# A change to a kernel

A Trainium2 kernel in raw Bass. Each change is traced through the code before it is run; then its result is given, and at the end why.

## The inputs

From the reference program:

~~~python
D_MODEL = 1024
BATCH = 1
SEQ = 512
DEPTH = 1
CHUNK = 64
N_META = 16
PAD = CHUNK - N_META
A_KDIM = 128
A_HEADS = D_MODEL // A_KDIM
A_FDIM = A_HEADS * A_KDIM
A_WIDTH = D_MODEL // 2
A_VDIM = A_WIDTH // A_HEADS
POOL_WINDOWS = (2, 4, 8, 16)
B_GROUPS = 4
B_WIDTH = D_MODEL // 2
B_GDIM = B_WIDTH // B_GROUPS
N_BRANCH = 2
SPLITS = (A_FDIM, 2 * A_FDIM, 2 * A_FDIM + A_WIDTH, 2 * A_FDIM + 2 * A_WIDTH,
          2 * A_FDIM + 2 * A_WIDTH + B_WIDTH, 2 * A_FDIM + 2 * A_WIDTH + B_WIDTH + D_MODEL)
IN_COLS = 2 * A_FDIM + 2 * A_WIDTH + B_WIDTH + N_BRANCH * D_MODEL
D_FF = ((8 * D_MODEL // 3 + 127) // 128) * 128
CONV_W = 3
EPS = 1e-6
BLOCK_Q = 128
RMS_EPS = 1e-6
MLA_HEADS = 16
MLA_Q_RANK = 256
MLA_KV_RANK = 128
MLA_NOPE_DIM = 64
MLA_ROPE_DIM = 32
MLA_V_DIM = 64
MLA_WIDTH = MLA_HEADS * MLA_V_DIM
MLA_SCALE = 1.0 / math.sqrt(MLA_NOPE_DIM + MLA_ROPE_DIM)
ROPE_THETA = 10000.0
FOX_HEADS = 16
FOX_HEAD_DIM = 64
FOX_WIDTH = FOX_HEADS * FOX_HEAD_DIM
def setup_inputs(seed=0):
    out = dict(first_inputs(seed))
    for name, value in second_inputs(seed + 1).items():
        if name != "x":
            out[name + "_2"] = value
    return out
def setup_inputs(seed=0):
    import zlib
    import numpy as np
    out = dict(_drawn_inputs(seed))
    spreads = {}
    factors = {'b_f': 8.0, 'conv_b': 7.901}
    for name, (base, spread) in spreads.items():
        noise = np.random.default_rng([zlib.crc32(name.encode()), seed]).standard_normal(out[name].shape)
        drawn = base * np.exp(spread * noise) if base else spread * noise
        out[name] = __import__('jax').numpy.asarray(drawn.astype(out[name].dtype))
    for name, factor in factors.items():
        out[name] = (out[name] * factor).astype(out[name].dtype)
    return out
~~~

## The kernel

This version passes the check below. Parts that the changes do not touch are left out, as marked.

~~~python
from contextlib import ExitStack
import numpy as np
import concourse.bass as bass
from concourse import mybir
F32 = mybir.dt.float32
F32R = mybir.dt.float32r
BF16 = mybir.dt.bfloat16
U8 = mybir.dt.uint8
ALU = mybir.AluOpType
ACT = mybir.ActivationFunctionType
AX = mybir.AxisListType
P = 128
D = 1024
KT = D // P
NM = 16
SEQ = 512
# ... lines 17 to 20 left out
D_FF = 2816
FT = D_FF // P
POOL_WINDOWS = (2, 4, 8, 16)
PADC = 16
# ... lines 25 to 30 stand in the diff
QW = NOPE + ROPE
DV = 64
QB = SEQ // P
# ... lines 34 to 74 left out
        self.unit, self.col, self.kt, self.x, self.k0 = unit, col, kt, x, k0
        self.mode, self.slot, self.first, self.last, self.name = mode, slot, first, last, name
class Plan:
    def __init__(self):
        self.units = []
        self.pieces = []
        self.tile = {}
        self.unit_end = []
# ... lines 83 to 98 stand in the diff
            self.tile[name] = [slot, 0, self.uses[slot]]
            self.uses[slot] += 1
# ... lines 101 to 106 stand in the diff
    def two(names, w, col0, x, kt=KT, mode="full"):
# ... lines 108 to 123 left out
    for j in range(2):
# ... lines 125 to 133 stand in the diff
            pl.piece(("pool", g), pl.pool_unit, 128 * g, 1, "pd", slot=(n + 1) % 2, k0=g)
# ... lines 135 to 153 left out
        for i, (k0, kt) in enumerate(((0, 8), (8, 8), (16, 6))):
# ... lines 155 to 163 left out
    for i, name in enumerate((("ckv", 0), ("kpe", 0))):
# ... lines 165 to 173 stand in the diff
    for hd in range(HEADS):
        pl.piece(("mq", hd), pl.uq[hd // 8], 128 * (hd % 8), 2, "cq", "real", slot=0)
# ... lines 176 to 184 left out
    order = [("xq", 0), ("xk", 0)]
    for x in range(1, KT):
        order += [("xq", x), ("xk", x)]
    for kind, x in order:
# ... lines 189 to 204 left out
def build_program(nc: bass.Bass, a, out):
    pl = make_plan()
    NU = len(pl.units)
    ctx = ExitStack()
    with ctx:
        def at(name, shape, dt, offset):
            size = int(np.prod(shape[1:])) * {F32: 4, F32R: 4, BF16: 2, U8: 1}[dt]
            return nc.alloc_sbuf_tensor_at(name, shape, dt, offset=offset), offset + size
        def sem(name):
# ... lines 214 to 228 stand in the diff
        pair1, o = at("pair1", [P, P], F32, o)
# ... lines 230 to 235 left out
        A = (o + 31) // 32 * 32
        B = A + KT * T * 4
        C = B + 2 * KT * T * 4
        hT, _ = at("hT", [P, KT, T], F32, A)
        mix, _ = at("mix", [P, KT, T], F32, A)
        omla, _ = at("omla", [P, KT, SEQ], F32, A)
        zhi, e = at("zhi", [P, KT, T], F32R, B)
        zlo, _ = at("zlo", [P, KT, T], F32R, e)
# ... lines 244 to 260 left out
        AVOFF = e
# ... lines 262 to 265 left out
        og, e = at("og", [P, 4, T], F32, e)
        pin, e = at("pin", [P, 4, T + PADC], F32, e)
# ... lines 268 to 276 left out
        pp = [at(f"pp{i}", [P, T + PADC], F32, GOFF + i * (T + PADC) * 4)[0] for i in range(2)]
# ... lines 278 to 284 stand in the diff
        ga2, _ = at("ga2", [P, 4, T], F32, C)
        ga = lambda k: pin[:, k, 0:T] if k < 4 else ga2[:, k - 4, :]
        oahi, e2 = at("oahi", [P, 4, T], F32R, C + 10240)
        oalo, e2 = at("oalo", [P, 4, T], F32R, e2)
        hT2, _ = at("hT2", [P, KT, T], F32, AVOFF)
# ... lines 290 to 314 left out
        r1, _ = at("r1", [P, SEQ], F32, N0)
        r1l, _ = at("r1l", [P, SEQ], F32, C + 2 * FT * SEQ * 4)
        r2t, _ = at("r2t", [P, SEQ], F32, C + (2 * FT + 1) * SEQ * 4)
        htok, e = at("htok", [P, QB, D], F32, C)
        vtok, e = at("vtok", [P, 5, D], F32, e)
        YOFF = e
# ... lines 321 to 335 left out
        fgt, _ = at("fgt", [64, 2, T], F32, N0)
# ... lines 337 to 347 left out
        e2 = YOFF + 2 * (1344 + 14 * P) * 4
        fq = [at(f"fq{i}", [P, SEQ], F32, e2 + i * SEQ * 4)[0] for i in range(2)]
        fk, e2 = at("fk", [P, T], F32, e2 + 2 * SEQ * 4)
        assert e2 <= MIXOFF
        mtok, _ = at("mtok", [P, QB, D], F32, C + 16384)
        fjunk, _ = at("fjunk", [P, 4, QB, 256], F32, YOFF)
        gpost, _ = at("gpost", [P, D], F32, C + 32768)
# ... lines 355 to 358 left out
        fsum, g12 = small[:, 96:112], small[:, 112:120]
# ... lines 360 to 367 stand in the diff
# ... lines 368 to 382 left out
        spilled, h_back = sem("spilled"), sem("h_back")
        mix_ready, mix2_ready = sem("mix_ready"), sem("mix2_ready")
        mixhi_ready, mixz_ready = sem("mixhi_ready"), sem("mixz_ready")
# ... lines 386 to 422 left out
        mla, fox = Attn("mla_"), Attn("fox_")
# ... lines 424 to 440 left out
        order = [(("v", j), []) for j in range(4)] + [(n, []) for n in (("q", 0), ("q", 1), ("f", 0), ("f", 1))]
        qf_tiles = [[("q", 2 * p), ("q", 2 * p + 1), ("f", 2 * p), ("f", 2 * p + 1)] for p in range(4)]
        beside = (qf_tiles[1] + [("pin", g) for g in range(4)], qf_tiles[2] + [("og", g) for g in range(4)],
                  qf_tiles[3] + [("g", 0, k) for k in range(4)],
                  [("g", 0, k) for k in range(4, 8)] + [("g", 1, k) for k in range(4)])
        for p, tiles in enumerate(beside):
            for i, n in enumerate(tiles):
# ... lines 448 to 452 left out
                order.append((n, steps))
# ... lines 454 to 459 stand in the diff
# ... lines 460 to 479 left out
        def _(sp):
            sp.dma_start(xm[:, :], a["meta_tokens"]).then_inc(x_in, 16)
            for cols in (slice(0, D // 2), slice(D // 2, D)):
# ... lines 483 to 497 stand in the diff
                        dst = raw[s][:, :].rearrange("p (k h c) -> p k h c", k=2, h=8)
                        hs = slice(part[1], part[1] + 8)
                        for k in range(2):
# ... lines 501 to 507 stand in the diff
                        src = a["w_pool"][0].rearrange("g c d -> c g d")
                        dst = raw[s][:, 0:512].rearrange("p (g d) -> p g d", g=4)
                    else:
# ... lines 511 to 517 stand in the diff
            trig_at = next(p.unit for p in pl.pieces if p.name == ("dn", 6)) + 2
            gpost_at = next(p.unit for p in pl.pieces if p.name == ("hy", 1, 6))
# ... lines 520 to 552 left out
                    sp.wait_ge(pe_mark, pl.tile[("dn", 7)][1])
# ... lines 554 to 559 left out
        def _(pool):
# ... lines 561 to 568 left out
# ... lines 569 to 591 stand in the diff
            X = {"z": (zhi, zlo), "ob": (obhi, oblo), "oa": (oahi, oalo), "g": (ghi, glo), "cq": (cqhi, cqlo),
                 "y": (yhi, ylo), "mx": (zhi, zlo)}
            at_piece = [0]
            def gemm_pair(names, x_wait):
                parts = [gemm_steps(name) for name in names]
# ... lines 597 to 599 left out
                for ins in ends:
                    ins.then_inc(pe_mark, 1)
            def gemm(name, x_wait=None):
                step = gemm_steps(name)
                p = pl.pieces[at_piece[0] - 1]
                for k in range(p.kt):
                    if x_wait is not None:
                        pe.wait_ge(x_wait, p.k0 + k + 1)
                    ins = step(k)
                ins.then_inc(pe_mark, 1)
            def gemm_steps(name):
                p = pl.pieces[at_piece[0]]
                assert p.name == name, (p.name, name)
# ... lines 613 to 624 stand in the diff
                        last = p.last and k == p.kt - 1 and w == 1
                        if p.mode == "values":
                            t0, _ = chunk(p.k0)
# ... lines 628 to 852 left out
            tile_freed(pe, ("dn", 6))
            tile_freed(pe, ("dn", 7))
# ... lines 855 to 926 left out
            def attention(A, project, between):
                for h in range(HEADS + 2):
                    project(h)
                    if h < HEADS:
                        scores(A, h, 0)
                        scores(A, h, 1)
                    if h >= 2:
                        weigh(A, h - 2)
                    between(h)
                    for i in range(4):
                        if 1 <= h <= HEADS:
                            turn(A, h - 1, i)
                        if h < HEADS and i < 2:
                            scores(A, h, i + 2)
# ... lines 941 to 973 left out
            def fox_project(h):
                if h == 0:
                    gemm(("xq", 0))
                    gemm(("xk", 0))
                    gemm(("xq", 1))
# ... lines 979 to 982 left out
            pe.wait_ge(acc_free[1], pl.tile[("xv", KT - 1)][2] + 1)
# ... lines 984 to 996 left out
        def _(act):
            steps, table = [0], [None]
            def A_(out_, in_, func, **kw):
                if func in (ACT.Silu, ACT.Sigmoid):
                    table[0] = func
                assert func not in (ACT.Exp, ACT.Ln) or table[0] == "log_exp"
                return nc.scalar.activation(out_, in_, func, **kw)
# ... lines 1004 to 1007 left out
            def tick(ins):
                steps[0] += 1
# ... lines 1010 to 1015 stand in the diff
# ... lines 1016 to 1028 left out
            def norm_hi(n, k):
                act.wait_ge(n.zt_ready, k + 1)
                A_(n.dst(k)[0], n.ztb[k % 2][:, :], ACT.Copy).then_inc(n.zhi_ready, 1)
            for k in range(KT):
                act.wait_ge(h_copied, k + 2)
                norm_sq(norm1, k)
# ... lines 1035 to 1043 stand in the diff
                    log_exp()
# ... lines 1045 to 1076 left out
            for name, hooks in order:
# ... lines 1078 to 1103 left out
                elif kind == "pool":
                    A_(halves(obhi[:, h, :]), src, ACT.Copy, scale=col("pscale", h)).then_inc(obhi_ready, 1)
# ... lines 1106 to 1112 left out
                else:
# ... lines 1114 to 1119 stand in the diff
            log_exp()
            for t in range(4):
# ... lines 1122 to 1127 left out
                act.wait_ge(on_ready, t + 1)
# ... lines 1129 to 1141 stand in the diff
            for k in range(KT):
                norm_hi(norm2, k)
            for j in range(FT // 2):
                for k in (2 * j, 2 * j + 1):
                    tile_done(act, ("u", k))
# ... lines 1147 to 1161 stand in the diff
                A_((qb[k % 2] if k else sumb)[:, :], hT[:, k, NM:T], ACT.Square, scale=col("final", k)).then_inc(fsq, 1)
# ... lines 1163 to 1194 left out
            for k in range(2):
                compressed(k, ("cq", k))
# ... lines 1197 to 1202 stand in the diff
            h_out(4, 5)
# ... lines 1204 to 1215 left out
            tick(A_(f1, f1, ACT.Exp, scale=-1.0))
# ... lines 1217 to 1222 stand in the diff
                    act.wait_ge(mla.s_done, 4 * (x - 1))
                tile_free(A_(halves(kh[x % 2][0:NOPE, :]), acc_full(("mk", x), slice(0, NOPE)), ACT.Copy), ("mk", x))
            def attention(A, project, ahead, after):
                log_exp()
                for h in range(HEADS + 2):
                    project(h)
                    for i in range(4):
                        if h < HEADS:
                            if h >= 2 and i == 0:
                                act.wait_ge(A.g_turned, 4 * (h - 1))
                            act.wait_ge(A.m_ready, 4 * h + i + 1)
                            s = 4 * (h % 2) + i
                            dst = Pm[h % 2][:, ATT_OFF[i]:ATT_OFF[i] + ATT_N[i]]
                            dst = halves(dst) if i == 3 else dst
                            A_(dst, s_view(i), ACT.Exp, bias=negmax[:, s:s + 1],
                               accum_out=rowsum[:, s:s + 1]).then_inc(A.p_exp, 1)
                        if i == 1:
                            ahead(h)
                        if h >= 2 and i == 1:
                            x, r = h - 2, 64 * (h % 2)
                            act.wait_ge(A.o_done, x + 1)
                            A_(omla[r:r + 64, x // 2, :], PS[r:r + 64, 7, :], ACT.Copy).then_inc(A.o_ready, 1)
                        if 1 <= h <= HEADS and i in (1, 3):
                            x, g = h - 1, i - 1
                            act.wait_ge(A.g_turned, 4 * x + g + 1)
                            if x >= 2:
                                act.wait_ge(A.o_done, x - 1)
                            rows, n = (NM, 512) if g == 0 else (P, 384)
                            A_(PT[x % 2][0:rows, G_COL[g]:G_COL[g] + n], PS[0:rows, 2, 0:n], ACT.Copy)\
                                .then_inc(A.pt_a, 1)
                        if i == 2:
                            after(h)
            def mla_project(h):
# ... lines 1256 to 1261 stand in the diff
            attention(mla, mla_project, lambda h: None, mla_after)
            def gated(kind, A, b):
                act.wait_ge(A.o_ready, HEADS)
                for k in range(KT):
                    tile_done(act, (kind, k))
                    if k >= 2:
                        act.wait_ge(ygt, KT * b + k - 1)
# ... lines 1269 to 1274 stand in the diff
                    if k >= 2:
# ... lines 1276 to 1281 stand in the diff
                tile_done(act, ("xv", k))
# ... lines 1283 to 1288 stand in the diff
                    act.wait_ge(fox_lo, 3 * (2 * x - 2))
                tile_free(A_(fq[x % 2][:, :], acc_real(("xq", x)), ACT.Copy, scale=FOX_SCALE), ("xq", x))
            def fk_out(x):
                tile_done(act, ("xk", x))
                if x:
                    act.wait_ge(fox_lo, 3 * 2 * x)
                tile_free(A_(halves(fk[:, :]), acc_full(("xk", x)), ACT.Copy), ("xk", x))
            def split_hi(h):
# ... lines 1297 to 1300 left out
                tile_freed(act, ("xq", h // 2))
                tile_freed(act, ("xk", h // 2))
                q = fq[h // 2 % 2]
                A_(xqa[i][r, :], q[r, :], ACT.Copy).then_inc(fox_hi, 1)
                A_(xka[i][r, :], fk[r, :], ACT.Copy).then_inc(fox_hi, 1)
                A_(xqb[i][r, :], q[r, :], ACT.Copy).then_inc(fox_hi, 1)
                A_(xka[i][o, :], fk[r, :], ACT.Copy).then_inc(fox_hi, 1)
            def fox_project(h):
                if h == 0:
                    act.wait_ge(xv_turned, KT)
# ... lines 1311 to 1317 stand in the diff
            def fox_after(h):
# ... lines 1319 to 1324 left out
            tile_done(act, ("hg", 1, 7))
            for k in range(KT):
                act.wait_ge(mix2_ready, k + 1)
                A_(zhi[:, k, 0:SEQ], mix2[:, k, :], ACT.Copy).then_inc(fmixhi, 1)
            log_exp()
            for j in range(4):
                for i in range(QB):
                    n = ("fin", j, i)
# ... lines 1333 to 1338 stand in the diff
                        tick(A_(v, v, ACT.Ln, scale=1.0 / D, bias=epst))
# ... lines 1340 to 1342 left out
        def _(dve):
            V = nc.vector
            steps = [0]
            def tick(ins):
                steps[0] += 1
# ... lines 1348 to 1353 stand in the diff
                    if k > 1:
# ... lines 1355 to 1395 left out
            def norm_zt(n, k):
                if k == 0:
                    dve.wait_ge(n.rb_ready, 1)
                V.scalar_tensor_tensor(out=n.ztb[k % 2][:, :], in0=n.src(k), scalar=col(n.gain, k),
                                       in1=n.rbb[:, :], op0=ALU.mult, op1=ALU.mult).then_inc(n.zt_ready, 1)
            def norm_lo(n, k):
                dve.wait_ge(n.zhi_ready, k + 1)
                h_, l_ = n.dst(k)
                V.tensor_tensor(l_, n.ztb[k % 2][:, :], h_.bitcast(F32), ALU.subtract).then_inc(n.z_ready, 1)
            def norm_split(n):
                for k in range(n.K + 1):
                    if k < n.K:
                        if k >= 2:
                            dve.wait_ge(n.z_ready, k - 1)
# ... lines 1410 to 1416 stand in the diff
# ... lines 1417 to 1539 left out
                tile_freed(dve, ("pin", g))
# ... lines 1541 to 1568 left out
            for idx, (name, hooks) in enumerate(order):
# ... lines 1570 to 1577 left out
                if kind == "f":
# ... lines 1579 to 1584 left out
                    V.tensor_scalar(k_, f, -1.0, 1.0, ALU.mult, ALU.add).then_inc(f_ready, 1)
                    dve.wait_ge(ln_ready, h + 1)
                    V.tensor_tensor_scan(f, rmask[:, :], f, 0.0, ALU.mult, ALU.add).then_inc(a_ready, 1)
                if name == ("q", 5):
                    dve.wait_ge(spilled, 16)
# ... lines 1590 to 1592 left out
                elif kind == "og" and 1 <= h <= 2:
# ... lines 1594 to 1603 stand in the diff
                                            in1=E[1][:, t % 2, :], op0=ALU.mult, op1=ALU.mult))
                settle()
                V.tensor_tensor(oT[:, t, :], oT[:, t, :], og[:, t, :], ALU.mult).then_inc(on_ready, 1)
# ... lines 1607 to 1612 stand in the diff
                tile_freed(dve, ("g", 1, k))
                if k >= 2:
                    dve.wait_ge(mix_ready, k - 1)
# ... lines 1616 to 1629 stand in the diff
# ... lines 1630 to 1635 left out
            for j in range(FT // 2):
                for k in (2 * j, 2 * j + 1):
# ... lines 1638 to 1640 left out
                        tile_freed(dve, ("vv", k - 2))
                    tick(V.tensor_scalar(c, u[:, NM:T], col("convw", 2 * FT + k), col("convb", k), ALU.mult, ALU.add))
                    settle()
                    tick(V.scalar_tensor_tensor(out=c, in0=u[:, NM - 1:T - 1], scalar=col("convw", FT + k), in1=c,
                                                op0=ALU.mult, op1=ALU.add))
# ... lines 1646 to 1651 stand in the diff
# ... lines 1652 to 1655 left out
                for k in (2 * j, 2 * j + 1):
# ... lines 1657 to 1662 stand in the diff
                for x, (sq_, acc) in enumerate(((qa, suma), (qb, sumb))):
                    dve.wait_ge(fsq, 2 * k + x + 1)
                    if k > 1:
# ... lines 1666 to 1675 stand in the diff
# ... lines 1676 to 1701 left out
            for k in range(KT + 1):
                if k < KT:
# ... lines 1704 to 1707 left out
                    V.scalar_tensor_tensor(out=nzt[k % 2][:, NM:T], in0=hT[:, k, NM:T], scalar=g12[:, k:k + 1],
                                           in1=nrb[:, NM:T], op0=ALU.mult, op1=ALU.mult).then_inc(h1_z, 1)
                if k:
                    dve.wait_ge(h1_hi, k)
                    V.tensor_tensor(zlo[:, k - 1, NM:T], nzt[(k - 1) % 2][:, NM:T], zhi[:, k - 1, NM:T].bitcast(F32),
                                    ALU.subtract).then_inc(h1_lo, 1)
            dve.wait_ge(r1_ready, 1)
# ... lines 1715 to 1720 stand in the diff
# ... lines 1721 to 1735 left out
            for i in range(5):
                for j in range(2):
                    n = ("mv", i, j)
# ... lines 1739 to 1744 stand in the diff
                    for i in range(4):
                        if h < HEADS:
                            dve.wait_ge(A.s_done, 4 * h + i + 1)
                            s = 4 * (h % 2) + i
                            V.tensor_reduce(negmax[:, s:s + 1], s_view(i), AX.XY if i == 3 else AX.X, ALU.max,
                                            negate=True).then_inc(A.m_ready, 1)
                        if i == 1:
                            between(h)
                        if 1 <= h <= HEADS and i >= 2:
                            x, g = h - 1, 2 * i - 3
                            dve.wait_ge(A.g_turned, 4 * x + g + 1)
                            if x >= 2:
                                dve.wait_ge(A.o_done, x - 1)
                            n = 512 if g == 1 else 384
                            V.tensor_copy(PT[x % 2][:, G_COL[g]:G_COL[g] + n], PS[:, 3, 0:n]).then_inc(A.pt_v, 1)
                    if h < HEADS:
                        dve.wait_ge(A.p_exp, 4 * h + 4)
                        s = 4 * (h % 2)
                        tick(V.reciprocal(rinv, rowsum[:, s:s + 4]))
                        settle()
                        for i in range(4):
                            t = Pm[h % 2][:, ATT_OFF[i]:ATT_OFF[i] + ATT_N[i]]
                            ins = V.tensor_scalar(t, t, rinv[:, i:i + 1], None, ALU.mult)
                            if i < 3:
                                tick(ins)
                        ins.then_inc(A.p_ready, 1)
# ... lines 1771 to 1790 left out
# ... lines 1791 to 1796 stand in the diff
# ... lines 1797 to 1802 left out
            def gated(kind, A, b):
                dve.wait_ge(A.o_ready, HEADS)
                for k in range(KT):
# ... lines 1806 to 1808 left out
                    V.tensor_tensor(nzt[k % 2][:, 0:SEQ], omla[:, k, :], nsq[k % 2][:, 0:SEQ], ALU.mult).then_inc(ygt, 1)
# ... lines 1810 to 1817 stand in the diff
# ... lines 1818 to 1821 left out
                    if b:
# ... lines 1823 to 1832 stand in the diff
                tick(V.tensor_copy(xkb[i][o, :], nch[o, :].bitcast(F32)))
            settle()
            def split_lo(h):
                i, r = h % 2, slice(64 * (h % 2), 64 * (h % 2) + 64)
                o = slice(64 - r.start, 128 - r.start)
                dve.wait_ge(fox_hi, 4 * (h + 1))
                q = fq[h // 2 % 2]
# ... lines 1840 to 1846 stand in the diff
# ... lines 1847 to 1852 left out
            for j in range(4):
                cols = slice(256 * j, 256 * (j + 1))
                for i in range(QB):
                    n = ("fin", j, i)
                    dve.wait_ge(fin_sq, QB * j + i + 1)
# ... lines 1858 to 1863 stand in the diff
                        V.scalar_tensor_tensor(out=mtok[:, i, :], in0=mtok[:, i, :], scalar=ssum[:, i:i + 1],
                                               in1=htok[:, i, :], op0=ALU.mult, op1=ALU.add).then_inc(fin_out, 1)
# ... lines 1866 to 1881 left out
~~~

## The check

Each version is built for the chip and then run in the instruction-level simulator with its race detector on. The run must end, and the outputs must be finite and agree with the reference within bounds. A version can fail by a data race, a semaphore race, a deadlock, NaN or inf, wrong values, a read of memory that it has not written, or a refusal by the build. The simulator fills memory that was never written with NaN and refuses most reads of bytes that still belong to an earlier tile.

## Change 1, to the kernel above

~~~diff
--- before.py
+++ after.py
@@ -25,6 +25,7 @@
 CH = 128
 LEVELS = 7
 MASKC = 64 * (LEVELS + 1)
+RING = 3
 HEADS = 16
 ROPE = 32
 NOPE = 64
@@ -83,16 +84,19 @@
         self.uses = [0, 0]
         self.slot, self.before = [], []
         self.last, self.next_slot = {}, 0
+        self.turn = []
+        self.unit_of = {}
     def unit(self, parts, kt, cols, own_place=False):
         self.units.append((parts, kt, cols))
         self.unit_end.append(0)
-        self.before.append(self.last.get(self.next_slot))
-        self.slot.append(self.next_slot)
         if own_place:
-            self.before[-1] = None
+            self.before.append(None)
+            self.slot.append(RING)
         else:
+            self.before.append(self.last.get(self.next_slot))
+            self.slot.append(self.next_slot)
             self.last[self.next_slot] = len(self.units) - 1
-            self.next_slot = 1 - self.next_slot
+            self.next_slot = (self.next_slot + 1) % RING
         return len(self.units) - 1
     def piece(self, name, unit, col, kt, x, mode="full", slot=0, k0=0, first=True, last=True):
         if first:
@@ -101,6 +105,7 @@
         self.pieces.append(Piece(unit, col, kt, x, k0, mode, slot, first, last, name))
         self.tile[name][1] = len(self.pieces)
         self.unit_end[unit] = len(self.pieces)
+        self.unit_of.setdefault(name, []).append(unit)
 def make_plan():
     pl = Plan()
     n = 0
@@ -125,9 +130,10 @@
         pair("pin", B_IN, j)
     pair("q", A_Q, 2)
     pair("f", A_F, 2)
-    pl.pool_unit = pl.unit([("w_pool", 0, 0, 512, 0)], 1, 512, own_place=True)
     for j in range(2):
         u = pl.unit([("w_in", 0, A_OG + 256 * j, 256, 0)], KT, 256)
+        if j == 0:
+            pl.pool_unit = pl.unit([("w_pool", 0, 0, 512, 0)], 1, 512, own_place=True)
         for m in range(2):
             g = 2 * j + m
             pl.piece(("og", g), u, 128 * m, KT, "z", slot=n % 2)
@@ -165,9 +171,8 @@
         pl.piece(name, u, 128 * i, KT, "z", "full", slot=n % 2)
         n += 1
     pl.ukv = pl.unit([("w_ukv_2", 0, 0, 2048, 0)], 1, 2048)
-    pl.uq = [pl.unit([("w_uq", 0)], 2, 1024)]
-    pl.next_slot = 1 - pl.next_slot
-    pl.uq.append(pl.unit([("w_uq", 8)], 2, 1024))
+    pl.uq = [pl.unit([("w_uq", 8 * i)], 2, 1024) for i in range(2)]
+    pl.next_slot = pl.slot[pl.uq[0]]
     for i in range(5):
         for j in range(2):
             pl.piece(("mv", i, j), pl.ukv, j, 1, "ckv", "values", slot=j, k0=i)
@@ -214,15 +219,13 @@
             return ctx.enter_context(nc.semaphore(name))
         o = 16512
         raw, hi, lo = [], [], []
-        for i in range(2):
-            t, o = at(f"raw{i}", [P, 2048], F32, o)
+        for i in range(RING):
+            t, _ = at(f"raw{i}", [P, 2048], F32, o)
             raw.append(t)
-        for i in range(2):
+            t, o = at(f"wlo{i}", [P, 2048], F32R, o)
+            lo.append(t)
             t, o = at(f"whi{i}", [P, 2048], F32R, o)
             hi.append(t)
-        for i in range(2):
-            t, o = at(f"wlo{i}", [P, 2048], F32R, o)
-            lo.append(t)
         prm, o = at("prm", [P, 256], F32, o)
         ident, o = at("ident", [P, P], F32, o)
         ones, o = at("ones", [P, P], F32, o)
@@ -278,7 +281,11 @@
         P1_END = GOFF + 4 * T * 4 + 256
         assert P1_END <= nc.sbuf_usable_end, (P1_END, nc.sbuf_usable_end)
         wphi, e2 = at("wphi", [P, 512], F32R, A)
+        wpraw, _ = at("wpraw", [P, 512], F32, e2)
         wplo, e2 = at("wplo", [P, 512], F32R, e2)
+        raw.append(wpraw)
+        hi.append(wphi)
+        lo.append(wplo)
         pdhi = [at(f"pdhi{i}", [P, T], F32R, e2 + i * T * 4)[0] for i in range(2)]
         pdlo = [at(f"pdlo{i}", [P, T], F32R, e2 + (2 + i) * T * 4)[0] for i in range(2)]
         assert e2 + 4 * T * 4 <= B
@@ -360,8 +367,12 @@
         def col(name, k):
             r = ROWS[name][0]
             return prm[:, r + k:r + k + 1]
-        w_landed = [sem(f"w_landed{i}") for i in range(2)]
-        w_split = sem("w_split")
+        w_landed = [sem(f"w_landed{i}") for i in range(RING + 1)]
+        w_hi, w_lo = sem("w_hi"), sem("w_lo")
+        landed_at, n_landed = [], [0] * (RING + 1)
+        for parts, s_ in zip((x[0] for x in pl.units), pl.slot):
+            n_landed[s_] += 16 * sum(6 if x[0] == "w_uq" else 1 for x in parts)
+            landed_at.append(n_landed[s_])
         pe_mark = sem("pe_mark")
         acc_free = [sem(f"acc_free{i}") for i in range(2)]
         act_step, dve_step = sem("act_step"), sem("dve_step")
@@ -454,6 +465,23 @@
                 if n[0] == "og":
                     order.append((("pool", n[1]), []))
         order.append((("y", 0, 0), [(3, 9)]))
+        def U(name, i=0):
+            return pl.unit_of[name][i]
+        seq = [U(n) for n in (("v", 0), ("v", 2), ("q", 0), ("f", 0), ("q", 2), ("f", 2), ("pin", 0), ("pin", 2), ("q", 4),
+                              ("f", 4), ("og", 0), ("og", 2), ("q", 6), ("f", 6), ("g", 0, 0), ("g", 0, 2), ("g", 0, 4),
+                              ("g", 0, 6), ("g", 1, 0), ("g", 1, 2), ("y", 0, 0), ("y", 0, 2))]
+        by_unit = {}
+        for n, _ in order:
+            if n[0] != "pool":
+                by_unit.setdefault(U(n), []).append(n)
+        first_of, end_of = {}, {}
+        for u, ahead in zip(seq, seq[2:]):
+            more = (ahead, pl.pool_unit) if ahead == U(("og", 0)) else (ahead,)
+            first_of[by_unit[u][0]] = more
+            end_of[by_unit[u][-1]] = more
+        MZ_AT = {10: (U(("mz", 0)),), 15: (U(("mz", 2)),), 16: (U(("mz", 4)),)}
+        XU_AT = {1: (U(("xk", 2)),), 3: (U(("xq", 4)),), 5: (U(("xk", 4)),), 7: (U(("xq", 6)),), 9: (U(("xk", 6)),),
+                 11: (U(("xz", 0)),), 13: (U(("xz", 2)),), 15: (U(("xz", 4)),)}
         ROW_LOADS = (("norm1_g", 0, "norm1"), ("lb_logits", 0, "lb0"), ("b_f", 0, "bf"), ("head_norm_g", 0, "head"),
                      ("pool_scale", 0, "pscale"), ("norm2_g", 0, "norm2"), ("final_norm_g", 0, "final"),
                      ("pre_norm_g_2", 0, "pre"), ("mla_q_norm_g_2", 0, "qn"), ("mla_kv_norm_g_2", 0, "kvn"),
@@ -483,15 +511,16 @@
                 for i in range(QB):
                     sp.dma_start(xt[:, i, cols], a["x"][0, P * i:P * (i + 1), cols])\
                       .then_inc(x_in if cols.start == 0 else x2_in, 16)
-            landed = [0, 0]
             def dram(name):
                 t = a[name]
                 return t if len(t.shape) == 2 else t.rearrange("l k n -> (l k) n")
             def load(u):
                 parts, kt, cols = pl.units[u]
-                s = u % 2
-                if u >= 2:
-                    sp.wait_ge(w_split, 2 * (u - 1))
+                s = pl.slot[u]
+                if pl.before[u] is not None:
+                    sp.wait_ge(pe_mark, pl.unit_end[pl.before[u]])
+                if u == pl.pool_unit:
+                    sp.wait_ge(spilled, 16)
                 for part in parts:
                     if part[0] == "w_uq":
                         src = a["w_uq_2"][0].rearrange("(k p) (h c) -> p k h c", p=P, c=QW)
@@ -501,7 +530,6 @@
                             for d0, s0, n in ((0, 0, QW), (96, NOPE + 16, 16), (112, NOPE, 16)):
                                 sp.dma_start(dst[:, k, :, d0:d0 + n], src[:, k, hs, s0:s0 + n])\
                                   .then_inc(w_landed[s], 16)
-                                landed[s] += 16
                         continue
                     name, row0, col0, n, d0 = part
                     if name == "w_pool":
@@ -511,7 +539,6 @@
                         src = dram(name)[row0:row0 + kt * P, col0:col0 + n].rearrange("(k p) c -> p k c", p=P)
                         dst = raw[s][:, 0:kt * cols].rearrange("p (k c) -> p k c", k=kt)[:, :, d0:d0 + n]
                     sp.dma_start(dst, src).then_inc(w_landed[s], 16)
-                    landed[s] += 16
             spill_at = 3
             back_at = next(p.unit for p in pl.pieces if p.name == ("y", 1, 0))
             meta_at = next(p.unit for p in pl.pieces if p.name == ("dn", 0)) + 1
@@ -569,23 +596,6 @@
             pool.wait_ge(const_ready, 5)
             nc.gpsimd.memset(pair1[64:P, 64:P], 1.0).then_inc(const_ready, 1)
             pool.wait_ge(const_ready, 6)
-            landed = [0, 0]
-            for u in range(NU):
-                parts, kt, cols = pl.units[u]
-                s, n = u % 2, kt * cols
-                landed[s] += 16 * sum(6 if p[0] == "w_uq" else 1 for p in parts)
-                pool.wait_ge(w_landed[s], landed[s])
-                if pl.before[u] is not None:
-                    pool.wait_ge(pe_mark, pl.unit_end[pl.before[u]])
-                hi_, lo_ = hi[pl.slot[u]], lo[pl.slot[u]]
-                if u == pl.pool_unit:
-                    pool.wait_ge(spilled, 16)
-                    hi_, lo_ = wphi, wplo
-                nc.gpsimd.tensor_scalar(hi_[:, 0:n], raw[s][:, 0:n], 1.0, 1.0, ALU.mult, ALU.mult)\
-                  .then_inc(w_split, 1)
-                pool.wait_ge(w_split, 2 * u + 1)
-                nc.gpsimd.tensor_tensor(lo_[:, 0:n], raw[s][:, 0:n], hi_[:, 0:n].bitcast(F32), ALU.subtract)\
-                  .then_inc(w_split, 1)
         @block.tensor
         def _(pe):
             mm, tr = nc.tensor.matmul, nc.tensor.transpose
@@ -613,12 +623,12 @@
                 at_piece[0] += 1
                 parts, kt, cols = pl.units[p.unit]
                 s = pl.slot[p.unit]
-                pe.wait_ge(w_split, 2 * p.unit + 2)
+                pe.wait_ge(w_lo, p.unit + 1)
                 slot, _, uses = pl.tile[name]
                 if p.first and uses:
                     pe.wait_ge(acc_free[slot], uses)
                 W = [t[:, 0:kt * cols].rearrange("p (k c) -> p k c", k=kt)
-                     for t in ((wphi, wplo) if p.x == "pd" else (hi[s], lo[s]))]
+                     for t in (hi[s], lo[s])]
                 def step(k):
                     for w, x in ((0, 0), (0, 1), (1, 0)):
                         first = p.first and k == 0 and w == 0 and x == 0
@@ -1010,6 +1020,15 @@
                 ins.then_inc(act_step, 1)
             def settle():
                 act.wait_ge(act_step, steps[0])
+            n_high = [0]
+            def w_high(*units):
+                for u in units:
+                    assert u == n_high[0], (u, n_high)
+                    n_high[0] += 1
+                    _, kt, cols = pl.units[u]
+                    s_ = pl.slot[u]
+                    act.wait_ge(w_landed[s_], landed_at[u])
+                    A_(hi[s_][:, 0:kt * cols], raw[s_][:, 0:kt * cols], ACT.Copy).then_inc(w_hi, 1)
             def norm_sq(n, k):
                 dst = n.sqb[k % 2]
                 if n.summed:
@@ -1035,9 +1054,11 @@
             log_exp()
             act.wait_ge(lb_sub, 1)
             A_(lbe, lbt, ACT.Exp).then_inc(lb_exp, 1)
+            w_high(0)
             norm_rb(norm1)
             for k in range(KT):
                 norm_hi(norm1, k)
+            w_high(1)
             def rec_step(p, i):
                 b = 9 * p
                 def level_exp(x):
@@ -1114,6 +1135,8 @@
                     tile_free(A_(halves(pin[:, h, PADC:]), src, ACT.Copy), name)
                 if hooks and hooks[-1][1] == 0:
                     rec_after(hooks[-1][0])
+                w_high(*first_of.get(name, ()))
+            w_high(U(("y", 0, 4)), U(("y", 0, 6)))
             act.wait_ge(o_copied, 20)
             for t in range(2):
                 A_(E[0][:, t, :], oT[:, t, :], ACT.Square).then_inc(osq, 1)
@@ -1129,13 +1152,19 @@
                 A_(oahi[:, t, :], oT[:, t, :], ACT.Copy).then_inc(oahi_ready, 1)
                 if t < 2:
                     A_(E[0][:, t, :], oT[:, t + 2, :], ACT.Square).then_inc(osq, 1)
+                w_high((U(("g", 1, 4)), U(("g", 1, 6)), U(("y", 1, 0)), U(("y", 1, 2)))[t])
             for k in range(4, KT):
                 tile_done(act, ("g", 1, k))
                 tile_free(A_(halves(ga(k)), acc_full(("g", 1, k)), ACT.Sigmoid), ("g", 1, k))
+            w_high(U(("y", 1, 4)), U(("y", 1, 6)))
             for k in range(KT):
                 act.wait_ge(mix_ready, k + 1)
                 A_(zhi[:, k, :], mix[:, k, :], ACT.Copy).then_inc(mixhi_ready, 1)
-            for k in range(KT):
+                if k in (4, 6):
+                    w_high(U(("out", k - 4)))
+            for k in range(KT):
+                if k % 2 == 0:
+                    w_high((U(("out", 4)), U(("out", 6)), U(("u", 0)), U(("vv", 0)))[k // 2])
                 tile_freed(act, ("out", k))
                 norm_sq(norm2, k)
             norm_rb(norm2)
@@ -1147,15 +1176,22 @@
                     if k >= 2:
                         act.wait_ge(c_ready, k - 1)
                     tile_free(A_(halves(ub[k % 2][:, :]), acc_full(("u", k)), ACT.Copy), ("u", k))
+                    if k % 2 == 0:
+                        w_high(U(("u", k + 2)) if k + 2 < FT else U(("dn", 0)))
                 for k in (2 * j, 2 * j + 1):
                     act.wait_ge(c_ready, k + 1)
                     A_(cb[k % 2][:, :], cb[k % 2][:, :], ACT.Silu).then_inc(silu_ready, 1)
+                w_high(U(("vv", 2 * j + 2)) if 2 * j + 2 < FT else U(("dn", 0), 1))
                 for k in (2 * j, 2 * j + 1):
                     tile_freed(act, ("vv", k))
                     A_(ghi[:, k, :], gt[k % 2][:, :], ACT.Copy).then_inc(ghi_ready, 1)
             log_exp()
             for k in range(KT):
+                if k % 2 == 0:
+                    w_high(U(("dn", k), 2), U(("dn", k + 2)) if k + 2 < KT else U(("cq", 0)))
                 tile_freed(act, ("dn", k))
+                if k % 2 == 1:
+                    w_high(U(("dn", k + 1), 1) if k + 1 < KT else U(("ckv", 0)))
                 if k >= 3:
                     act.wait_ge(fadd, 2 * (k - 2))
                 A_((qa[k % 2] if k else suma)[:, :], hT[:, k, NM:T], ACT.Square).then_inc(fsq, 1)
@@ -1197,6 +1233,7 @@
                 act.wait_ge(h1_ready, KT)
                 norm_sq(normq, k)
                 h_out(2 * k, 2 * k + 1)
+            w_high(pl.ukv)
             compressed(2, ("ckv", 0))
             norm_rb(normq)
             norm_sq(normk, 0)
@@ -1217,6 +1254,7 @@
             settle()
             A_(f1, f1, ACT.Ln, bias=ones[0:HEADS, 0:1]).then_inc(fl_abs, 1)
             h_out(6, 7)
+            w_high(*pl.uq)
             def k_out(x):
                 tile_done(act, ("mk", x))
                 if x >= 2:
@@ -1256,6 +1294,7 @@
                 if h == 0:
                     k_out(0)
                     k_out(1)
+                w_high(*MZ_AT.get(h, ()))
             def mla_after(h):
                 if 1 <= h < HEADS - 1:
                     k_out(h + 1)
@@ -1269,6 +1308,12 @@
                     tile_free(A_(nsq[k % 2][:, 0:SEQ], acc_real((kind, k)), ACT.Silu), (kind, k))
                     act.wait_ge(ygt, KT * b + k + 1)
                     A_(yhi[:, k, :], nzt[k % 2][:, 0:SEQ], ACT.Copy).then_inc(yhi_r, 1)
+                    if k == 2:
+                        w_high(U((kind, 6)))
+                    elif k == 4:
+                        w_high(U(("hg", b, 0)))
+                    elif k == 6:
+                        w_high(U(("hy", b, 0)))
             def gates(b):
                 act.wait_ge(y_ready, KT * (b + 1))
                 for k in range(KT):
@@ -1276,6 +1321,11 @@
                         tile_freed(act, ("hy", b, k - 2))
                     tile_done(act, ("hg", b, k))
                     tile_free(A_(nsq[k % 2][:, 0:SEQ], acc_real(("hg", b, k)), ACT.Sigmoid), ("hg", b, k))
+                    nxt = [U(("xv", 0)), U(("xv", 2))] if b == 0 else [U(("fin", 0, 0)), U(("fin", 1, 0))]
+                    if k % 2 == 0:
+                        w_high(U(("hg", b, k + 2)) if k + 2 < KT else nxt[0])
+                    else:
+                        w_high(U(("hy", b, k + 1)) if k + 1 < KT else nxt[1])
             gated("mz", mla, 0)
             gates(0)
             for k in range(KT):
@@ -1283,6 +1333,8 @@
                 if k >= 2:
                     act.wait_ge(xv_turned, k - 1)
                 tile_free(A_(halves(nzt[k % 2][:, :]), acc_full(("xv", k)), ACT.Copy), ("xv", k))
+                if k % 2 == 0:
+                    w_high((U(("xv", 4)), U(("xv", 6)), U(("xq", 0)), U(("xk", 0)))[k // 2])
             def fq_out(x):
                 tile_done(act, ("xq", x))
                 if x >= 2:
@@ -1311,7 +1363,9 @@
                     fq_out(0)
                     fk_out(0)
                     split_hi(0)
+                    w_high(U(("xq", 2)))
                     fq_out(1)
+                w_high(*XU_AT.get(h, ()))
             def fox_ahead(h):
                 if h < HEADS - 1:
                     split_hi(h + 1)
@@ -1333,6 +1387,8 @@
                     tile_done(act, n)
                     A_(fjunk[:, j, i, :], acc_real(n, n=256), ACT.Square, accum_out=fsum[:, 4 * i + j:4 * i + j + 1])\
                         .then_inc(fin_sq, 1)
+                    if i == 1 and j < 2:
+                        w_high(U(("fin", j + 2, 0)))
                     if j == 3:
                         v = ssum[:, i:i + 1]
                         act.wait_ge(fin_sum, i + 1)
@@ -1348,6 +1404,16 @@
                 ins.then_inc(dve_step, 1)
             def settle():
                 dve.wait_ge(dve_step, steps[0])
+            n_low = [0]
+            def w_low(*units):
+                for u in units:
+                    assert u == n_low[0], (u, n_low)
+                    n_low[0] += 1
+                    _, kt, cols = pl.units[u]
+                    s_, n_ = pl.slot[u], kt * cols
+                    dve.wait_ge(w_hi, u + 1)
+                    V.tensor_tensor(lo[s_][:, 0:n_], raw[s_][:, 0:n_], hi[s_][:, 0:n_].bitcast(F32), ALU.subtract)\
+                     .then_inc(w_lo, 1)
             def norm_add(n, k):
                 if k:
                     dve.wait_ge(n.sq_ready, k + 1)
@@ -1410,7 +1476,9 @@
                         norm_zt(n, k)
                     if k >= 1:
                         norm_lo(n, k - 1)
+            w_low(0)
             norm_split(norm1)
+            w_low(1)
             def values_out(j, turned, copied, dst):
                 dve.wait_ge(turned, j + 1)
                 V.tensor_copy(dst[0:NM, 0, P * j:P * (j + 1)], PS[0:NM, 5, 0:P]).then_inc(copied, 1)
@@ -1594,10 +1662,18 @@
                     pool_prep(h + 1)
                 elif kind == "pool":
                     pool_out(h)
+                w_low(*end_of.get(name, ()))
+            def mix_lo(k):
+                dve.wait_ge(mixhi_ready, k + 1)
+                dve.wait_ge(mix_ready, k + 1)
+                V.tensor_tensor(zlo[:, k, :], mix[:, k, :], zhi[:, k, :].bitcast(F32), ALU.subtract)\
+                 .then_inc(mixz_ready, 1)
             for t in range(4):
                 for k in (2 * t, 2 * t + 1):
                     if k:
                         branch_b(k)
+                if t == 0:
+                    w_low(U(("y", 0, 4)), U(("y", 0, 6)))
                 tile_freed(dve, ("og", t))
                 dve.wait_ge(orn, t + 1)
                 tick(V.scalar_tensor_tensor(out=oT[:, t, :], in0=oT[:, t, :], scalar=col("head", t),
@@ -1607,6 +1683,8 @@
                 dve.wait_ge(oahi_ready, t + 1)
                 V.tensor_tensor(oalo[:, t, :], oT[:, t, :], oahi[:, t, :].bitcast(F32), ALU.subtract)\
                  .then_inc(oa_ready, 1)
+                w_low((U(("g", 1, 4)), U(("g", 1, 6)), U(("y", 1, 0)), U(("y", 1, 2)))[t])
+            w_low(U(("y", 1, 4)), U(("y", 1, 6)))
             for k in range(KT):
                 n = ("y", 1, k)
                 tile_done(dve, n)
@@ -1616,14 +1694,16 @@
                 tile_free(V.tensor_tensor(halves(tmp[k % 2][:, :]), acc_full(n), halves(ga(k)), ALU.mult), n)
                 tile_freed(dve, n)
                 V.tensor_tensor(mix[:, k, :], mix[:, k, :], tmp[k % 2][:, :], ALU.add).then_inc(mix_ready, 1)
-            for k in range(KT):
-                dve.wait_ge(mixhi_ready, k + 1)
-                dve.wait_ge(mix_ready, k + 1)
-                V.tensor_tensor(zlo[:, k, :], mix[:, k, :], zhi[:, k, :].bitcast(F32), ALU.subtract)\
-                 .then_inc(mixz_ready, 1)
+                if k:
+                    mix_lo(k - 1)
+                if k in (5, 7):
+                    w_low(U(("out", k - 5)))
+            mix_lo(KT - 1)
             dve.wait_ge(h_back, 16)
             dve.wait_ge(mixz_ready, KT)
             for k in range(KT):
+                if k % 2 == 0:
+                    w_low((U(("out", 4)), U(("out", 6)), U(("u", 0)), U(("vv", 0)))[k // 2])
                 n = ("out", k)
                 tile_done(dve, n)
                 tile_free(V.tensor_tensor(halves(hT[:, k, :]), acc_full(n), halves(hT2[:, k, :]), ALU.add), n)
@@ -1646,6 +1726,7 @@
                     settle()
                     V.scalar_tensor_tensor(out=c, in0=u[:, NM - 2:T - 2], scalar=col("convw", k), in1=c,
                                            op0=ALU.mult, op1=ALU.add).then_inc(c_ready, 1)
+                w_low(U(("u", 2 * j + 2)) if 2 * j + 2 < FT else U(("dn", 0)))
                 for k in (2 * j, 2 * j + 1):
                     n = ("vv", k)
                     tile_done(dve, n)
@@ -1657,6 +1738,7 @@
                     dve.wait_ge(ghi_ready, k + 1)
                     V.tensor_tensor(glo[:, k, :], gt[k % 2][:, :], ghi[:, k, :].bitcast(F32), ALU.subtract)\
                      .then_inc(g_ready, 1)
+                w_low(U(("vv", 2 * j + 2)) if 2 * j + 2 < FT else U(("dn", 0), 1))
             tick(V.tensor_tensor(g12, prm[:, ROWS["final"][0]:ROWS["final"][0] + KT],
                                  prm[:, ROWS["pre"][0]:ROWS["pre"][0] + KT], ALU.mult))
             def sums_add(k):
@@ -1666,10 +1748,12 @@
                         dve.wait_ge(fadd, 2 * (k - 2) + x + 1)
                     V.tensor_tensor(acc[:, :], acc[:, :], sq_[k % 2][:, :], ALU.add).then_inc(fadd, 1)
             for j in range(4):
+                w_low(U(("dn", 2 * j), 2), U(("dn", 2 * j + 2)) if j < 3 else U(("cq", 0)))
                 for k in (2 * j, 2 * j + 1):
                     n = ("dn", k)
                     tile_done(dve, n)
                     tile_free(V.tensor_tensor(hT[:, k, NM:T], acc_real(n), hT[:, k, NM:T], ALU.add), n)
+                w_low(U(("dn", 2 * j + 2), 1) if j < 3 else U(("ckv", 0)))
                 for k in (2 * j, 2 * j + 1):
                     if k:
                         sums_add(k)
@@ -1715,6 +1799,7 @@
             for k in range(KT):
                 V.scalar_tensor_tensor(out=hT[:, k, NM:T], in0=hT[:, k, NM:T], scalar=col("final", k), in1=r1[:, :],
                                        op0=ALU.mult, op1=ALU.mult).then_inc(h1_ready, 1)
+            w_low(pl.ukv)
             norm_split(normq)
             dve.wait_ge(normq.z_ready, 2)
             norm_split(normk)
@@ -1739,6 +1824,8 @@
                     rows = NM if i == 0 else P
                     tile_done(dve, n)
                     tile_free(V.tensor_copy(vtok[0:rows, i, SEQ * j:SEQ * (j + 1)], acc_real(n, slice(0, rows))), n)
+                if i == 1:
+                    w_low(*pl.uq)
             def attention(A, project, between):
                 for h in range(HEADS + 2):
                     project(h)
@@ -1791,6 +1878,7 @@
             def mla_project(h):
                 if h >= 2:
                     gate_sums(h - 2)
+                w_low(*MZ_AT.get(h - 1, ()))
                 for x in ([0, 1] if h == 0 else [h + 1]):
                     if x < HEADS:
                         n = ("mq", x)
@@ -1810,8 +1898,17 @@
                     dve.wait_ge(yhi_r, KT * b + k + 1)
                     V.tensor_tensor(ylo[:, k, :], nzt[k % 2][:, 0:SEQ], yhi[:, k, :].bitcast(F32), ALU.subtract)\
                      .then_inc(y_ready, 1)
+                    if k == 3:
+                        w_low(U((kind, 6)))
+                    elif k == 5:
+                        w_low(U(("hg", b, 0)))
+                    elif k == 7:
+                        w_low(U(("hy", b, 0)))
             def gates(b):
+                nxt = [U(("xv", 0)), U(("xv", 2))] if b == 0 else [U(("fin", 0, 0)), U(("fin", 1, 0))]
                 for k in range(KT):
+                    if k % 2 == 0:
+                        w_low(U(("hg", b, k + 2)) if k + 2 < KT else nxt[0])
                     n = ("hy", b, k)
                     tile_done(dve, n)
                     tile_freed(dve, ("hg", b, k))
@@ -1823,10 +1920,14 @@
                         tile_freed(dve, n)
                         V.tensor_tensor(mix2[:, k, :], mix2[:, k, :], nzt[k % 2][:, 0:SEQ], ALU.add)\
                          .then_inc(mix2_ready, 1)
+                    if k % 2 == 1:
+                        w_low(U(("hy", b, k + 1)) if k + 1 < KT else nxt[1])
             gated("mz", mla, 0)
             gates(0)
             for k in range(KT):
                 values_out(k, xv_turned, xv_copied, vtok)
+                if k % 2 == 0:
+                    w_low((U(("xv", 4)), U(("xv", 6)), U(("xq", 0)), U(("xk", 0)))[k // 2])
             settle()
             for i in range(2):
                 o = slice(64 - 64 * i, P - 64 * i)
@@ -1840,7 +1941,12 @@
                 V.tensor_tensor(xqa[i][o, :], q[r, :], xqa[i][r, :].bitcast(F32), ALU.subtract).then_inc(fox_lo, 1)
                 V.tensor_tensor(xkb[i][r, :], fk[r, :], xka[i][r, :].bitcast(F32), ALU.subtract).then_inc(fox_lo, 1)
                 V.tensor_copy(xqb[i][o, :], pick[o, h:h + 1].bitcast(F32).broadcast_to([64, SEQ])).then_inc(fox_lo, 1)
-            attention(fox, lambda h: split_lo(0) if h == 0 else None, lambda h: split_lo(h + 1) if h < HEADS - 1 else None)
+            def fox_project(h):
+                if h == 0:
+                    split_lo(0)
+                    w_low(U(("xq", 2)))
+                w_low(*XU_AT.get(h - 1, ()))
+            attention(fox, fox_project, lambda h: split_lo(h + 1) if h < HEADS - 1 else None)
             gated("xz", fox, 1)
             dve.wait_ge(y_ready, 2 * KT)
             gates(1)
@@ -1858,6 +1964,8 @@
                     if j == 3:
                         V.tensor_reduce(ssum[:, i:i + 1], fsum[:, 4 * i:4 * i + 4], AX.X, ALU.add).then_inc(fin_sum, 1)
                     tile_free(V.tensor_tensor(mtok[:, i, cols], acc_real(n, n=256), gpost[:, cols], ALU.mult), n)
+                    if i == 3 and j < 2:
+                        w_low(U(("fin", j + 2, 0)))
                     if j == 3:
                         tile_freed(dve, n)
                         dve.wait_ge(fin_rstd, i + 1)
~~~

### Trace

**1. Diff in order.**
- `RING = 3`. `unit` rotates three slots, and an `own_place` unit gets slot 3 with `before` None. `unit_of` maps a name to its units.
- The pool unit is now created after the first og unit. `uq` is two plain units, then `next_slot = slot[uq[0]]`.
- SBUF: `raw{i}` and `wlo{i}` share an offset, followed by `whi{i}`. `wpraw` shares with `wplo` in region A.
- Semaphores: four `w_landed`, with `w_hi` and `w_lo` replacing `w_split`. `landed_at` is a table.
- `seq`, `first_of`, `end_of`, `MZ_AT`, `XU_AT` are schedules.
- SP `load` waits for `pe_mark`, and for `spilled` on the pool unit.
- The GpSimd split loop is gone. PE waits for `w_lo`.
- ACT gets `w_high` calls, DVE gets `w_low` calls, and `mix_lo` moves into the y loop.

**2. Space.** Old: six 8192-byte tiles, 49152. New: per slot `t, _ = at(f"raw{i}"...)` does not advance, then wlo and whi do, so 3 × 16384 = 49152. `prm` starts where it did. `wpraw` adds nothing, as its end is discarded and `wplo` follows at the same e2.

**3. Is the in-place subtraction sound?** `V.tensor_tensor(lo[s_]..., raw[s_]..., hi[s_]..., ALU.subtract)` writes the bytes it reads, with equal 4-byte width, start and step. The Vector engine page warns of partial overlap in 2-port modes; this overlap is exact, and `tensor_tensor` has no 2-port mode. Hi is an ACT Copy into F32R, lo a DVE write into F32R; both operands are SBUF tiles at partition 0. Legal.

**4. Slot reuse.** Unit 3 takes slot 0. SP executes `sp.wait_ge(pe_mark, pl.unit_end[pl.before[3]])`, so unit 0's pieces are complete. PE had waited for `w_lo >= 1`, which follows `w_hi >= 1`; ACT's read of raw and DVE's write of lo are therefore ordered before the DMA. ACT's overwrite of hi waits on `w_landed`, which follows that DMA. Closed for every slot.

**5. Landed counts.** Does a wait get met by another unit's increments? The next load into a slot starts after PE consumed the previous one, so only one unit is in flight per semaphore. `w_uq` issues 2 × 3 DMAs, matching the 6 in `landed_at`; the full 16s are awaited, as the DMA page requires.

**6. Pool region.** `wpraw` lands at A + 2048, over hT. The load waits for `spilled`. Earlier loads on the same SP queue waited for completed z GEMMs, hence for norm1's reads of hT. PE takes `hi[3]`, which is `wphi` by the append. Closed.

**7. Early schedule.** `zip(seq, seq[2:])`: after the first tile of v0, ACT makes hi of q0; its slot 2 is fresh. A middle trip: after the first q4 tile, og0 and pool. Last: g(1,2) gives y(0,2). Unit order og0, pool, og2 fits `assert u == n_high[0]`. A first tile of u being done means PE left u−1, whose slot u+2 takes, so the load can complete. DVE follows after u's last tile, while PE still holds u+1.

**8. y and out: can ACT block on a load that needs DVE, which waits for ACT?** y(0,6) takes y(0,0)'s slot and needs pieces y(0,0) and y(0,1), which need neither new weights nor y(0,4). At t=0, g(1,4) needs y(0,2) and y(0,3); DVE ran `branch_b(1)` before `on_ready` 1, so both accumulators are free. At t=3, y(1,2) needs g(1,4), g(1,5), whose accumulators `branch_b(6)` and `branch_b(7)` free before `on_ready` 4. y(1,6) needs y(1,0), whose `w_lo` came at t=2. out0 at k=4 follows `mix_ready` 5, so y(1,3) is done. Early `mix_lo` writes zlo only after y(1,0), later on PE than every z reader g.
The out loop relies on norm2's square adds being interleaved with the out tiles; those DVE lines are left out.

**9. u, vv, dn.** j=0: u2 takes out6's slot, vv2 takes u0's after `c_ready` 2. j=10: dn0's first unit takes vv18's slot; its second takes u20's. Each is finished when ACT asks.
dn: at k=0 ACT does dn0's third unit then dn2's first, whose slot is that of dn0's first; PE needs only g and lo made earlier. At k=3 the call stands before `act.wait_ge(fadd, 2 * (k - 2))`, so DVE, blocked in `w_low` for dn4's second, is served. At k=6 ACT has passed `fadd >= 6`, met by `sums_add(3)` in j=1. Third units, then cq0 and ckv, keep the asserted order. SP's wait for dn7 does not close a loop if it stands after the load of dn6's third unit; its place is left out.

**10. ukv and uq.** DVE's `w_low(pl.ukv)` waits for an ACT instruction that stands before `norm_rb(normq)`. DVE's next step, `norm_split`, already needs that later `norm_rb`. No new cycle. `w_low(*pl.uq)` at i == 1 leaves PE able to compute only a couple more mv tiles; ACT must pass `h_out(6, 7)` meanwhile. PE's ordering of those turns is left out.

**11. Attention.** Slots: ukv c, uq0 a, uq1 b; then mz0 a, mz2 b, mz4 c. mz0 at h=10 needs mq7; mz2 at 15 needs mq15, mz4 at 16 needs mk15, whose ACT copy is at h=14. DVE's `h - 1` gives 11, 16, 17, and h reaches 17. Closed.
Fox: xk2 at h=1 needs xq1, copied at h=0. xq4 at 3 needs xk1. xz4 at 15 needs xk7, a head-14 operand. DVE makes lo of xk2 at h=2, of xk6 at h=10, before their heads need them.

**12. gated, gates, xv, fin.** mz6 at k=2 takes mz0's slot. In gates k=0 makes hg2, k=1 makes hy2 over hg0's slot, with hg1 done; k=2 makes hg4 over hy0's, where done hg2 implies done hy1. k=7 makes xv2 over hg6's. DVE's even call precedes its hy tile, but ACT's matching call waits only for hg tiles and hy frees two back, already given. fin3 at j=1 takes fin0's slot, all four pieces done. The last unit is made: the list ends complete.

**13. Orphans.** Every printed `w_split` wait is replaced, and `landed` is removed along with its uses. GpSimd keeps only the constants. The new Copy calls do not upset the `assert` on Exp and Ln.

**14. Weighing.** No printed line fails. The greatest risk is a cycle through SP's left-out waits near `back_at` and `meta_at`, or through the h turns. The riskiest access, the DMA over the shared raw/lo bytes, is closed by `sp.wait_ge(pe_mark, pl.unit_end[pl.before[u]])`. The forecast is a pass, with deadlock as the chief alternative.

Verdict before the run: it passes the check (chance of passing: 75 in 100).

### Result

The version passed the check. It also gave the right result on a Trainium2 chip.

## Why change 1 passed

A near version read memory that it had not written, or went out of bounds:

~~~text
RuntimeError: Attempt to read data for sbuf tensor wlo1_53 (id: 10) accessed memory that's potentially conflicting with
  - raw1_52 (line 217, 
~~~

From that version to this one:

~~~diff
--- before.py
+++ after.py
@@ -480,5 +480,5 @@
             first_of[by_unit[u][0]] = more
             end_of[by_unit[u][-1]] = more
-        MZ_AT = {10: (U(("mz", 0)),), 16: (U(("mz", 2)),), 17: (U(("mz", 4)),)}
+        MZ_AT = {10: (U(("mz", 0)),), 15: (U(("mz", 2)),), 16: (U(("mz", 4)),)}
         XU_AT = {1: (U(("xk", 2)),), 3: (U(("xq", 4)),), 5: (U(("xk", 4)),), 7: (U(("xq", 6)),), 9: (U(("xk", 6)),),
                  11: (U(("xz", 0)),), 13: (U(("xz", 2)),), 15: (U(("xz", 4)),)}
@@ -1021,6 +1021,9 @@
             def settle():
                 act.wait_ge(act_step, steps[0])
+            n_high = [0]
             def w_high(*units):
                 for u in units:
+                    assert u == n_high[0], (u, n_high)
+                    n_high[0] += 1
                     _, kt, cols = pl.units[u]
                     s_ = pl.slot[u]
@@ -1402,6 +1405,9 @@
             def settle():
                 dve.wait_ge(dve_step, steps[0])
+            n_low = [0]
             def w_low(*units):
                 for u in units:
+                    assert u == n_low[0], (u, n_low)
+                    n_low[0] += 1
                     _, kt, cols = pl.units[u]
                     s_, n_ = pl.slot[u], kt * cols
~~~

The schedule is kept by hand in two places, and PE waits on a bare count, `pe.wait_ge(w_lo, p.unit + 1)`. It is right only if DVE makes every unit's lo, in unit order. ACT calls `MZ_AT.get(h, ())`, but DVE calls `MZ_AT.get(h - 1, ())`. With `range(HEADS + 2)` the last h is 17, so DVE's last usable key is 16. Here the keys are 10, 15 and 16, and DVE serves them at h = 11, 16 and 17.

The near version had keys 10, 16 and 17. ACT reached 17, but DVE never did, so the lo of mz4 was never made. The next `w_low`, for mz6, raised `w_lo` to the count that PE awaits for mz4. PE then read `lo` over bytes last written as `raw`.

Counted without the pool unit, ukv is unit 70, slot 70 mod 3 = 1. `pl.next_slot = pl.slot[pl.uq[0]]` gives mz0, mz2 and mz4 slots 2, 0 and 1. That matches the `wlo1` and `raw1` of the message, so mz4 is the likely unit. The added `assert u == n_low[0]` would stop such a gap while building. The rule comes from the code; the message supports it.

The trace in hindsight. The forecast was right. Step 11 decided it, with "DVE's `h - 1` gives 11, 16, 17, and h reaches 17": the place where the near version failed.

Recounts agree: 3 × 16384 = 49152; six DMAs per `w_uq`; y(1,6) over y(1,0); dn0's first unit over vv18's slot; `fadd` 6 after `sums_add(3)`; mz4 over ukv's slot.

Step 14 ranked the DMA over the shared bytes as riskiest. That line is sound, but the near fault was a missing lo.

Steps 8, 9 and 10 left DVE's norm2 adds, SP's wait near dn7 and PE's turns to left-out lines. The pass settles those doubts for the simulator, and the right chip result shows that the chip run finished.

To carry over. When work moves onto two engines through one table read at different offsets, check that each engine's loop reaches every key. A counting semaphore lets a later unit's increment stand in for a skipped one.
